# A change to a kernel

A Trainium2 kernel in raw Bass. Each change is traced through the code before it is run; then its result is given, and at the end why.

## The inputs

From the reference program:

~~~python
D_MODEL = 1024
BATCH = 1
SEQ = 1024
DEPTH = 1
N_MIXERS = 2
POOL_EXPAND = 2
D_POOL = POOL_EXPAND * D_MODEL
POOL_WINDOWS = (2, 4, 8, 16)
N_POOL_GROUPS = len(POOL_WINDOWS)
POOL_GROUP = D_POOL // N_POOL_GROUPS
HEAD_DIM = 64
N_HEADS = D_MODEL // HEAD_DIM
N_KV = 4
HPG = N_HEADS // N_KV
D_ATT = N_HEADS * HEAD_DIM
D_KV = N_KV * HEAD_DIM
N_BRANCH = 3
CMP_BLOCK = 32
CMP_STRIDE = 16
CMP_HIDDEN = 4 * HEAD_DIM
SEL_BLOCK = 64
SEL_TOPN = 8
WINDOW = 256
Q_BLOCK = 64
NSA_SPLITS = (D_ATT, D_KV, D_KV, D_KV, D_KV, D_KV, D_KV, D_ATT, N_BRANCH * N_HEADS)
NSA_VALUE_SLOTS = (2, 4, 6)
D_NSA_IN = sum(NSA_SPLITS)
N_POOL_LAYERS = (DEPTH + N_MIXERS - 1) // N_MIXERS
N_NSA_LAYERS = DEPTH // N_MIXERS
DN_ALPHA = (2.0 * DEPTH) ** 0.25
DN_BETA = (8.0 * DEPTH) ** -0.25
LN_EPS = 1e-5
NEG_INF = -1e30
FORCE_SCORE = 1e9
DEPTH_2 = 2
GRID_W = 64
CTX_LEN = 256
N_HEADS_2 = D_MODEL // HEAD_DIM
A_KV_HEADS = 4
A_GROUPS = N_HEADS_2 // A_KV_HEADS
A_WINDOW = 128
A_BLOCK = 128
def setup_inputs(seed=0):
    out = dict(first_inputs(seed))
    for name, value in second_inputs(seed + 1).items():
        if name != "x":
            out[name + "_2"] = value
    return out
def setup_inputs(seed=0):
    import zlib
    import numpy as np
    out = dict(_drawn_inputs(seed))
    spreads = {}
    factors = {'ln_b': 2.734,
     'pool_scale': 79.561,
     'b_ada_2': 8.0,
     'a_sink_2': 44.691,
     'b_rel_bias_2': 4.474,
     'ctx_2': 2.864}
    for name, (base, spread) in spreads.items():
        noise = np.random.default_rng([zlib.crc32(name.encode()), seed]).standard_normal(out[name].shape)
        drawn = base * np.exp(spread * noise) if base else spread * noise
        out[name] = __import__('jax').numpy.asarray(drawn.astype(out[name].dtype))
    for name, factor in factors.items():
        out[name] = (out[name] * factor).astype(out[name].dtype)
    return out
~~~

## The kernel

This version passes the check below. Parts that the changes do not touch are left out, as marked.

~~~python
from collections import namedtuple
from contextlib import ExitStack
import numpy as np
import concourse.bass as bass
from concourse import mybir
F32 = mybir.dt.float32
F32R = mybir.dt.float32r
ALU = mybir.AluOpType
ACT = mybir.ActivationFunctionType
P = 128
D = 1024
S = 1024
C = 256
TC = S + C
KT = D // P
HALF = 512
UNIT = KT * P
HD = 64
HEADS = 16
PAIRS = HEADS // 2
Q_SCALE = HD ** -0.5
# ... lines 22 to 26 left out
SLOTS = 4
GROUPS = 4
# ... lines 29 to 48 left out
LAT_CHUNKS = [(0, HALF), (HALF, HALF)]
ALL_CHUNKS = LAT_CHUNKS + [(S, C)]
# ... lines 51 to 57 left out
GRID = 64
ROWS = S // GRID
# ... lines 60 to 62 left out
LAT_KEYS = KEY_ROWS * KEY_COLS
KEYS = LAT_KEYS + C
KEY_TILES = KEYS // P
TAB_R, TAB_C = 23, 63
TAB_RUN = TAB_R * TAB_C - (7 * TAB_C + 15)
# ... lines 68 to 74 stand in the diff
V_TILE, V_TURNS, V_TILES = (0, 3), (2, 3), (S // P + C // P, 18)
STAGED = PAIRS - 2
A_PLAN = [[("k", 0), ("q", 0), ("v", 0), ("g", 0), ("t", 0)], [("q", 1), ("g", 1)], [("q", 2), ("k", 1), ("g", 2)],
          [("q", 3), ("v", 1), ("g", 3)]] + [[("q", j), ("g", j)] for j in range(4, PAIRS)]
# ... lines 79 to 85 left out
Chunk = namedtuple("Chunk", "index kind pair n unit t0 tn k0 steps")
def lay_out(layer, unit, index):
    turns = ([(0, 4), (4, 4), (8, 2)], [(0, 4), (4, 4), (8, 4), (12, 4), (16, 2)])[layer]
    stages = []
    for stage in PLANS[layer]:
        row = []
        for kind, pair in stage:
            if kind == "t":
                row += [Chunk(0, kind, pair, n, None, t0, tn, 0, tn) for n, (t0, tn) in enumerate(turns)]
            else:
                spans = LAT_CHUNKS if layer == 1 and kind in "qg" else ALL_CHUNKS
                row += [Chunk(0, kind, pair, n, unit, t0, tn, 0, KT) for n, (t0, tn) in enumerate(spans)]
# ... lines 98 to 100 left out
        row.sort(key=lambda c: (c.kind, c.pair, c.n) == ("g", PAIRS - 1, 1))
        stages.append([c._replace(index=index + n) for n, c in enumerate(row)])
        index += len(row)
    return stages, index
def out_chunks(layer, unit, index):
    early, first = ((0, 2), (0, 1))[layer], ((0, 2), (0,))[layer]
    order = [(o, n) for o in range(2) for n in early] if layer == 0 else [(o, n) for n in early for o in range(2)]
    row = [("p", o, n, o, 0, KT - 1) for o, n in order] + [("o", 2, n, 2, 0, KT) for n in first]
    row += [("o", 2, 1, 2, 0, KT)]
    row += [("o", o, n, o, 0, KT) for o in range(3, KT) for n in first]
    row += [("o", o, 1, KT + i, 0, KT) for i, o in enumerate(OUT_AGAIN[layer])]
    return [Chunk(index + i, kind, o, n, unit + u, *ALL_CHUNKS[n], k0, steps) for i, (kind, o, n, u, k0, steps) in enumerate(row)]
def last_steps(layer):
    return [c._replace(index=4 * layer + i, kind="r", k0=KT - 1, steps=1) for i, c in enumerate(sorted(EARLY[layer], key=lambda c: c.pair))]
# ... lines 115 to 120 left out
STAGES, OUTS = (A_STAGES, B_STAGES), (AO_CHUNKS, BO_CHUNKS)
EARLY = tuple([c for c in row if c.kind == "p"] for row in OUTS)
# ... lines 123 to 127 left out
def residual_counts():
    place, count = {}, [0, 0]
    for groups in RES:
        for i, group in enumerate(groups):
# ... lines 132 to 137 left out
HI_COUNT = {c.index: n + 1 for n, c in enumerate(c for row in B_STAGES for c in row if c.kind in "qk")}
POOL_LOW = ((1, 3, 5), ())
LOW_COUNT = tuple(KT - 1 - len(POOL_LOW[layer]) + (3, 2)[layer] for layer in range(2))
GATE_COUNT = {c.index: n + 1 for n, c in enumerate(c for row in A_STAGES + B_STAGES for c in row if c.kind == "g")}
# ... lines 142 to 146 left out
def unit_ends():
    ends = {}
    for g in range(GROUPS):
        for u in range(L1_UNITS):
            last = ("u", u) if u < 4 else ("z", u - 4) if u < 8 else ("m", 2 * (u - 8) + 1) if u < 10 else ("y", 2 * (u - 10) + 1)
            ends[g * L1_UNITS + u] = l1_chunk(g, *last, 0 if g == GROUPS - 1 and u >= 10 else 1) + 1
    for u in range(4):
        ends[GROUPS * L1_UNITS + u] = l1_chunk(GROUPS - 1, "y", 2 * u + 1, 1) + 1
    for row in A_STAGES + B_STAGES + [AO_CHUNKS, BO_CHUNKS]:
# ... lines 156 to 159 left out
def in_parts(row, parts):
    cost = [(c, k, c.tn * 0.00134 if c.kind != "t" else 0.11) for c in row for k in range(c.steps)]
    total, past = sum(t for _, _, t in cost), 0.0
    cut = [[] for _ in range(parts)]
    for c, k, t in cost:
        part = cut[min(parts - 1, int((past + t / 2) / total * parts))]
# ... lines 166 to 170 left out
    return cut
def early_parts(layer):
    a0, a1, b0, b1 = EARLY[layer]
    third = OUTS[layer][4]
# ... lines 175 to 181 stand in the diff
Y_FIRST = (((0, HALF), (S, C)), ((0, HALF),))
Y_LOADS = (16 * len(Y_FIRST[0]), 16 * (len(Y_FIRST[0]) + len(Y_FIRST[1])))
def ended(part):
    return [c for c, _, hi in part if hi == c.steps]
def rope_times(pair):
    parts, last = PARTS[0][pair], TILES[0] - 1
    times = {}
    for n, part in enumerate(parts):
        for c in ended(part):
            if c.kind in "qk" and c.n == 1:
                times[c.kind, c.pair] = tuple(min(n + d, last) for d in (1, 3, 4))
    return times
def rope_count(n):
# ... lines 195 to 202 left out
def build(nc, a):
    ctx = ExitStack()
    sems = {}
    def sem(name):
        sems[name] = ctx.enter_context(nc.semaphore(name))
        return sems[name]
    base = (nc.sbuf_base + 63) // 64 * 64
    at = [base]
    limit = nc.sbuf_usable_end
    def sb(name, shape, dt=F32, offset=None):
        size = 4 * int(np.prod(shape[1:]))
        size = (size + 31) // 32 * 32
        where = at[0] if offset is None else offset
        assert where + size <= limit, (name, where + size - limit)
        if offset is None:
            at[0] += size
        return nc.alloc_sbuf_tensor_at(name, shape, dt, offset=where)
    w_hi = sb("w_hi", [P, W_SLOTS, UNIT], F32R)
    w_lo_at = at[0]
    w_lo = sb("w_lo", [P, W_SLOTS, UNIT], F32R)
    w_raw = sb("w_raw", [P, W_SLOTS, UNIT], offset=w_lo_at)
    ident = sb("ident", [P, P])
# ... lines 225 to 231 left out
    corr = sb("corr", [P, GROUPS, PAD])
    stats = sb("stats", [P, ROW_SLOTS, 12])
    mean_var = sb("mean_var", [P, ROW_SLOTS, 2])
    neg_mean = sb("neg_mean", [P, ROW_SLOTS])
# ... lines 236 to 244 stand in the diff
    w_ada = sb("w_ada", [P, UNIT])
    act_at = at[0]
    act_buf = sb("act_buf", [P, KT, TC])
    region = at[0]
# ... lines 249 to 253 left out
    g_at = at[0]
# ... lines 255 to 259 left out
    def gate_tile(n):
        if n < 2:
            return sz01[:, n, :].rearrange("p (a b) -> p a b", b=C)
        return act_buf[:, 4 * (n - 2):4 * (n - 2) + 4, S:TC]
    at[0] = region
    u_hi = sb("u_hi", [P, KT, TC], F32R)
    u_lo_at = at[0]
    u_lo = sb("u_lo", [P, KT, TC], F32R)
    after_u = at[0]
    u_tmp = sb("u_tmp", [P, MOD_SLOTS, HALF], offset=after_u)
    x_hat = sb("x_hat", [P, 2, D], offset=after_u + 8192)
    res = sb("res", [P, 2, TC], offset=after_u + 16384)
# ... lines 272 to 274 left out
    at[0] = act_at
    a_y = [sb(f"a_y{n}", [P, TC]) for n in range(2)]
    prob_t = sb("prob_t", [P, 2, 2, KEY_TILES, P])
    logits = [sb(f"logits{n}", [P, KEYS + 2]) for n in range(SLOTS)]
    shared_end = at[0]
    av = [None, sb("a_v1", [P, TC // P, P])]
    a_mask = sb("a_mask", [P, 9 * P])
    assert at[0] <= region
# ... lines 283 to 286 left out
    y_all = sb("y_all", [P, KT, TC], offset=u_lo_at)
    def pair_of(name, length, *places):
        return [sb(f"{name}_{part}", [P, length], F32R, offset=where) for part, where in zip(("hi", "lo"), places)]
    def both(name, length, at0, at1):
        return [pair_of(f"{name}{n}", length, where, where + 4 * length) for n, where in enumerate((at0, at1))]
    aq = both("aq", TC, after_u, after_u + 8 * TC)
    at[0] = after_u + 16 * TC
    a_swap = sb("a_swap", [P, S])
    raw_q, raw_kv = sb("a_raw_q", [P, TC]), sb("a_raw_kv", [P, TC])
    ak_at = at[0]
    ak = both("ak", TC, ak_at, ak_at + 8 * TC)
    a_raw = {(kind, m): raw_kv for kind in "kv" for m in range(2)}
    a_raw["v", 0] = sb("a_raw_v0", [P, TC], offset=ak_at + 8 * TC)
    a_raw.update((("q", m), raw_q) for m in range(PAIRS))
    at[0] = ak_at + 16 * TC
    av[0] = sb("a_v0", [P, TC // P, P])
    rope_cos = sb("rope_cos", [P, S])
    rope_sin = sb("rope_sin", [P, S])
    bk1_at, bq1_at, bv0_at = after_u, after_u + 8 * TC, after_u + 8 * (TC + S)
    bv[0] = sb("b_v0", [P, 18, P], offset=bv0_at)
    bk0_at = bv0_at + 4 * 18 * P
    bk = both("bk", TC, bk0_at, bk1_at)
    bq = both("bq", S, bk0_at + 8 * TC, bq1_at)
    at[0] = bk0_at + 8 * (TC + S)
    early = (sb("early0", [P, 2, TC], offset=after_u), sb("early1", [P, 2, S], offset=bk0_at))
    b_vt = sb("b_vt", [P, 18 * P])
    bias = sb("bias", [P, 2, 2, KEYS])
    tab = [sb("tab0", [P, TAB_ROWS * TAB_C], offset=ada_at), sb("tab1", [P, TAB_ROWS * TAB_C])]
    psum = ctx.enter_context(nc.psum_tensor("psum", [P, 8 * HALF], F32))
    def bank(n, count=1):
        return psum[:, n * HALF:(n + count) * HALF]
    pj = [bank(6), bank(7)]
# ... lines 319 to 325 stand in the diff
    ada_products = bank(4, 2)
    residual = [nc.dram_tensor(f"residual{n}", [KT, P, TC if n == 0 else S], F32, kind="Internal").ap()
                for n in range(2)]
    staged = [nc.dram_tensor(f"staged{n}", [STAGED, P, TC if n == 0 else S], F32, kind="Internal").ap()
# ... lines 330 to 352 left out
    score_done, logit_done, prob_done = sem("score_done"), sem("logit_done"), sem("prob_done")
    rec_done, prob_scaled = sem("rec_done"), sem("prob_scaled")
# ... lines 355 to 362 left out
    block = ctx.enter_context(nc.Block())
# ... lines 364 to 374 left out
        return t[:, bass.ds(n, 1), lo:hi].rearrange("p a n -> p (a n)")
    def from_halves(ap):
        return ap.rearrange("p (h k n) -> p k h n", h=2, n=HD)
# ... lines 378 to 386 stand in the diff
            return P, [(P, (t - 1) * P, 2 * P), ctx], [t - 1, t, 8, 9], 5 * P
        return 0, [(0, (t - 1) * P, 3 * P), ctx], [t - 1, t, t + 1, 8, 9], 0
    def b_window(rows, half, cb):
        return rows.rearrange("p (r c) -> p r c", c=GRID)[:, 4 * half:4 * half + KEY_ROWS, KEY_COL[cb]:KEY_COL[cb] + KEY_COLS]
    def first_key(layer, t):
        return a_tile(t)[0] if layer == 0 else 0
    def turned_values(layer, pair, t, h):
        n, turns = 2 * (t - V_TILE[layer]) + h, V_TURNS[layer]
        there = (pair < PAIRS - 1 if layer == 1 else pair == 3) and 0 <= n < V_TILES[layer] // turns
# ... lines 396 to 404 stand in the diff
        pair, t = divmod(g - TILE0[layer], TILES[layer])
# ... lines 406 to 412 stand in the diff
        return ((ALL_CHUNKS[0], ALL_CHUNKS[2], ALL_CHUNKS[1]), LAT_CHUNKS)[layer]
    def mod_count(layer, ch):
        return len(MODS[0]) * layer + KT * (MOD_ORDER[layer].index(ch) + 1)
# ... lines 416 to 420 left out
    def _(sp):
# ... lines 422 to 436 left out
        for g in range(GROUPS):
            for u in range(L1_UNITS + (4 if g == GROUPS - 1 else 0)):
# ... lines 439 to 443 left out
                if g == GROUPS - 1 and u == 9:
                    sp.wait_ge(g_split, 8 * GROUPS)
                    sp.dma_start(act_buf[:, :, S:TC], a["ctx_t"]).then_inc(ctx_loaded, 16)
# ... lines 447 to 453 left out
        def store_y(layer, pair):
            sp.wait_ge(gated, TILE0[layer] + (pair + 1) * TILES[layer])
            buf = y_buf[layer][pair % 2]
            sp.dma_start(staged[layer][pair], buf[:, :]).then_inc(y_stored, 16)
        def load_y(layer, loaded, spans, chunks):
            sp.wait_ge(pj_done, chunks)
            sp.wait_ge(y_stored, 16 * STAGED * (layer + 1))
            for k in range(STAGED):
                for t0, tn in spans:
                    sp.dma_start(y_all[:, k, t0:t0 + tn], staged[layer][k, :, t0:t0 + tn]).then_inc(loaded[k], 16)
        def load_early(layer):
            sp.wait_ge(logit_done, STEP0[layer] + 2 * (PAIRS - 1) * TILES[layer])
# ... lines 466 to 474 left out
        def store_last():
            i = S // P - 1
            for h in range(2):
                half = slice(h * HALF, (h + 1) * HALF)
                sp.wait_ge(last_ready, h + 1)
                sp.dma_start(a["out"][i, :, half], out_tile[:, i % OUT_SLOTS, half]).then_inc(out_stored[i % OUT_SLOTS], 16)
        def load_out(layer):
            sp.wait_ge(logit_done, STEP0[layer] + 2 * PAIRS * TILES[layer])
            for n in range(2):
                load_res(layer, n)
            if layer == 1:
                sp.wait_ge(gated, TILE0[1] + PAIRS * TILES[1])
# ... lines 487 to 503 left out
        sp.dma_start(a_mask[:, :], a["a_mask"]).then_inc(mask_loaded, 16)
# ... lines 505 to 548 left out
    def _(pool):
        step = Chain(pool, pool_step)
# ... lines 551 to 597 left out
        def split_y(layer, *pairs):
            for k in pairs:
                if k < STAGED:
                    pool.wait_ge(y_loaded[k], Y_LOADS[layer])
                else:
                    pool.wait_ge(gated, TILE0[layer] + (k + 1) * TILES[layer])
# ... lines 604 to 608 left out
        def split_late(layer, *pairs):
            for k in pairs:
# ... lines 611 to 615 left out
                pool.tensor_copy(u_hi[:, k, HALF:S], src).then_inc(y_late_hi, 1)
                pool.wait_ge(y_late_hi, (KT - 1) * layer + k + 1)
                pool.tensor_tensor(u_lo[:, k, HALF:S], src, u_hi[:, k, HALF:S].bitcast(F32), ALU.subtract).then_inc(y_late, 1)
# ... lines 619 to 637 left out
        pool.wait_ge(gated, TILE0[1])
        pool.memset(bias[:, :, :, LAT_KEYS:KEYS], 0.0).then_inc(pool_step, 1)
# ... lines 640 to 651 left out
        def bias_tile(j, b):
# ... lines 653 to 655 left out
            r0, c0 = 11 - d, 31 - e
            for h in range(2):
                back, tile = LAST_BIAS_USE[b]
                pool.wait_ge(logit_done, (j - back) * B_STEPS + (STEP0[1] + 2 * tile + h + 1))
# ... lines 660 to 665 left out
                pool.tensor_tensor(dst, dst, rm, ALU.add).then_inc(bias_ready, 1)
# ... lines 667 to 699 left out
        def add_row(t):
            pool.wait_ge(out_scaled, t + 1)
            out = out_tile[:, t % OUT_SLOTS, :]
            pool.tensor_tensor(out, out, b_row[:, :], ALU.add).then_inc(out_ready, 1)
# ... lines 704 to 715 left out
    def _(pe):
# ... lines 717 to 721 left out
        def turn_tiles(out, source):
            for k in range(KT):
                for half in range(2):
                    r, c = slice(half * HD, (half + 1) * HD), half * HALF + k * HD
                    tr = pe.transpose(out[:, c:c + HD], source[k][r, :], ident[r, r])
# ... lines 727 to 738 left out
        def dense(c, unit, w0, xs, kts, h, low=None):
# ... lines 740 to 742 left out
            for k in range(kts):
# ... lines 744 to 746 left out
                mm = product(out, (w_hi[:, slot, w], w_lo[:, slot, w]), (xs[0][:, k, t], xs[1][:, k, t]), k == 0, k == kts - 1)
            mm.then_inc(pj_done, 1)
        def as_loaded():
            order = [(n, k) for k0 in (0, 3) for n in range(2) for k in range(k0, k0 + 3)] + [(n, k) for k in (6, 7) for n in range(2)]
            for n, k in order:
# ... lines 752 to 754 left out
                for h in range(2):
                    t = slice(h * HALF, (h + 1) * HALF)
                    mm = product((pj if n == 0 else ps_first)[h], (w_hi[:, n, w], w_lo[:, n, w]), (x_hi[:, k, t], x_lo[:, k, t]),
                                 k == 0, k == KT - 1)
                    if k == KT - 1:
                        mm.then_inc(pj_done, 1)
# ... lines 761 to 791 left out
        def work(layer, part):
            for c, lo, hi in part:
                out = pj[c.index % 2]
# ... lines 795 to 798 left out
                if c.kind == "t":
# ... lines 800 to 803 left out
                    for t in range(c.t0 + lo, c.t0 + hi):
                        mm = pe.transpose(out[:, (t - c.t0) * P:(t - c.t0 + 1) * P], rows[:, t * P:(t + 1) * P], ident[:, :])
                else:
                    slot = c.unit % W_SLOTS
                    for n in range(lo, hi):
                        k = c.k0 + n
                        w = slice(k * P, (k + 1) * P)
                        mm = product(out[:, 0:c.tn], (w_hi[:, slot, w], w_lo[:, slot, w]),
                                     (u_hi[:, k, c.t0:c.t0 + c.tn], u_lo[:, k, c.t0:c.t0 + c.tn]), n == 0, n == c.steps - 1)
                if hi == c.steps:
                    mm.then_inc(pj_done, 1)
        def scores(layer, g):
            pair, t, s = steps_of(layer, g)
            if s:
                pe.wait_ge(logit_done, s)
# ... lines 819 to 822 left out
                for c in CHUNKS[1]["q", pair] + CHUNKS[1]["k", pair]:
                    consumed(pe, c)
            (qh, ql), (kh, kl) = (aq[pair % 2], ak[pair // 4]) if layer == 0 else (bq[pair % 2], bk[pair % 2])
            if layer == 0:
# ... lines 827 to 840 stand in the diff
        def turn_probs(layer, g, h):
            pair, t, s = steps_of(layer, g)
            s += h
            pe.wait_ge(prob_scaled, s + 1)
# ... lines 845 to 856 stand in the diff
                for v in CHUNKS[layer]["v", pair + 1 if layer == 1 else 1]:
                    consumed(pe, v)
                for c, tile in enumerate(range(tiles.start, tiles.stop)):
                    for n in range(2):
                        r = slice(n * HD, (n + 1) * HD)
                        at = (key_tiles(layer, t) + c) * HD
                        tr = pe.transpose(ps_pt[n][:, at:at + HD], rows[r, tile * P:(tile + 1) * P], ident[r, r])
            tr.then_inc(pt_done, 1)
        def outputs(layer, g):
            pair, t, s = steps_of(layer, g)
            pe.wait_ge(pt_act, s + 2)
            pe.wait_ge(pt_dve, s + 2)
# ... lines 869 to 875 stand in the diff
            if t == 0 and pair == 0:
                for c in CHUNKS[layer]["t", 0]:
                    consumed(pe, c)
            if layer == 0:
                v, tiles = av[pair // 4], a_tile(t)[2]
# ... lines 881 to 890 stand in the diff
            ch = [t0 for t0, _ in ALL_CHUNKS].index(c.t0)
            if c.t0 in [d.t0 for d in row[:n]]:
                work(layer, [(c, lo, hi)])
# ... lines 894 to 897 left out
        def rest_of_start(layer, done):
            row = STAGES[layer][0]
            last_gate = [c for c in row if c.kind == "g"][-1]
            for n in range(done, len(row)):
                if row[n] is last_gate:
                    scores(layer, TILE0[layer])
# ... lines 904 to 945 left out
        def attention(layer):
            first, end = TILE0[layer], TILE0[layer] + PAIRS * TILES[layer]
            for g in range(first, end):
                pair, t, _ = steps_of(layer, g)
# ... lines 950 to 952 left out
                if pair == PAIRS - 1:
                    if t == 3:
                        pe.wait_ge(gated, g - 1)
                    for part in PARTS[layer][pair][t]:
# ... lines 957 to 978 left out
        def last_step(layer, c):
# ... lines 980 to 982 left out
            product(bank(c.index % 4)[:, 0:c.tn], (w_hi[:, slot, w], w_lo[:, slot, w]),
                    (u_hi[:, c.k0, c.t0:c.t0 + c.tn], u_lo[:, c.k0, c.t0:c.t0 + c.tn]), True, True).then_inc(last_done, 1)
        def output_projection(layer):
            n = len(EARLY[layer])
            third = OUTS[layer][n:n + (2, 1)[layer]]
# ... lines 988 to 1024 left out
    def _(act):
# ... lines 1026 to 1035 left out
        for k in range(KT):
            act.wait_ge(x_loaded[k], 16)
            act.activation(x_hi[:, k, :], act_buf[:, k, 0:S], ACT.Copy).then_inc(x_hi_done, 1)
# ... lines 1039 to 1041 left out
        for g in range(GROUPS):
            for i in range(4):
# ... lines 1044 to 1047 left out
                for h in range(2):
                    wait_chunk(l1_chunk(g, "u", i, h))
                    src, signal = (ps_first[h], u_first) if g == 0 and i == 1 else (pj[h], pj_free[h])
                    act.activation(u_pad[i % 2][:, PAD + h * HALF:PAD + (h + 1) * HALF], src, ACT.Copy).then_inc(signal, 1)
                for k in range(2 * i, 2 * i + 2) if g == 0 else ():
                    act.wait_ge(x_split, k + 1)
                    act.activation(act_buf[:, k, 0:S], act_buf[:, k, 0:S], ACT.Copy, scale=ALPHA_1).then_inc(x_scaled, 1)
            for i in range(4):
                for h in range(2):
                    wait_chunk(l1_chunk(g, "z", i, h))
                    act.activation(gate_tile(i)[:, 2 * h:2 * h + 2, :], pj[h].rearrange("p (a b) -> p a b", b=C),
                                   ACT.Silu).then_inc(pj_free[h], 1)
            for n in range(8):
                i, h = n // 2, n % 2
                after(act, pj_free[h], l1_chunk(g, "m", i, h) // 2 + 1)
                act.activation(g_hi[:, i, h * HALF:(h + 1) * HALF].rearrange("p (a b) -> p a b", b=C),
                               gate_tile(i)[:, 2 * h:2 * h + 2, :], ACT.Copy).then_inc(g_hi_done, 1)
        def modulate(layer, ch, *ks):
            t0, tn = ALL_CHUNKS[ch]
            q = 6 * layer + (2 if ch == 2 else 0)
            for k in ks:
# ... lines 1069 to 1073 left out
                act.activation(u_tmp[:, n % MOD_SLOTS, 0:tn], x, ACT.Identity, scale=f, bias=o)
                act.activation(u_hi[:, k, t0:t0 + tn], x, ACT.Identity, scale=f, bias=o).then_inc(mod_done, 1)
        def store_columns(ln, i, settle=False):
            n, t = LN0[ln] + i, LN_TILES[ln][i]
            act.wait_ge(ln_back, n + 1)
            act.activation(act_buf[:, :, t * P:(t + 1) * P].rearrange("p k (h n) -> p k h n", n=HD), from_halves(ps_back),
                           ACT.Copy).then_inc(ln_stored, 1)
            if settle:
                act.wait_ge(ln_stored, n + 1)
        def normalise(n, scaled):
# ... lines 1084 to 1087 left out
            act.activation(by_halves(x_hat[:, n % 2, :]), from_halves(ps_rows[s]), ACT.Identity, scale=rstd[:, s:s + 1],
                           bias=neg_mean[:, s:s + 1]).then_inc(ln_norm, 1)
        def take(layer, c):
            span, src = slice(c.t0, c.t0 + c.tn), pj[c.index % 2][:, 0:c.tn]
# ... lines 1092 to 1094 left out
            if c.kind == "g":
# ... lines 1096 to 1100 left out
                act.activation(y[:, span], src, ACT.Tanh, scale=0.5).then_inc(gate_tanh, 1)
            elif layer == 0:
# ... lines 1103 to 1107 left out
                act.activation(raw[:, span], src, ACT.Copy, scale=Q_SCALE if c.kind == "q" else 1.0).then_inc(
                    pj_free[c.index % 2], 1)
            elif c.kind == "q":
                hi = bq[c.pair % 2][0]
                act.activation(hi[:, span].rearrange("p (b r c) -> p b r c", b=4, r=8),
                               src.rearrange("p (r b c) -> p b r c", b=4, r=8), ACT.Copy).then_inc(b_hi_done, 1)
            elif c.kind == "k":
                act.activation(bk[c.pair % 2][0][:, span], src, ACT.Copy, scale=Q_SCALE).then_inc(b_hi_done, 1)
            else:
                if c.n == 0 and c.pair == 1:
                    act.wait_ge(pj_done, CHUNKS[1]["t", 0][-1].index + 1)
                elif c.n == 0 and c.pair:
                    act.wait_ge(pt_done, STEP0[1] + 2 * ((c.pair - 2) * TILES[1] + V_TILE[1]) + V_TILES[1] // V_TURNS[1])
                if c.n < 2:
                    for cb in range(4):
                        dst = b_vt[:, cb * HALF + c.n * C:cb * HALF + (c.n + 1) * C].rearrange("p (r c) -> p r c", c=KEY_COLS)
                        ins = act.activation(dst, src.rearrange("p (r c) -> p r c", c=GRID)[
                            :, :, KEY_COL[cb]:KEY_COL[cb] + KEY_COLS], ACT.Copy)
                else:
                    ins = act.activation(b_vt[:, 16 * P:18 * P], src, ACT.Copy)
                ins.then_inc(pj_free[c.index % 2], 1)
        def probs(layer, g, h):
            pair, t, s = steps_of(layer, g)
# ... lines 1131 to 1144 stand in the diff
            act.wait_ge(pt_done, s + h + 1)
            if g >= 2:
                act.wait_ge(pv_done, g - 1)
            tiles = turned_values(layer, pair, t, h)
            if tiles is not None:
                v = bv[(pair + 1) % 2] if layer == 1 else av[1]
                act.activation(v[:, tiles, 0:HD], ps_pt[0][:, n * HD:(n + V_TURNS[layer]) * HD].rearrange(
                    "p (t d) -> p t d", d=HD), ACT.Copy)
            act.activation(prob_t[:, g % 2, h, 0:n, 0:HD], ps_pt[0][:, 0:n * HD].rearrange("p (t q) -> p t q", q=HD),
                           ACT.Copy).then_inc(pt_act, 1)
        def first_probs(layer):
            for h in range(2):
                probs(layer, TILE0[layer], h)
            for h in range(2):
                divide(layer, TILE0[layer], h)
        def high_rows(kind):
            act.wait_ge(rope_added, "kq".index(kind) + 1)
            act.activation((aq if kind == "q" else ak)[0][0][:, :], a_raw[kind, 0][:, :], ACT.Copy).then_inc(rows_hi, 1)
# ... lines 1163 to 1207 left out
        def attention(layer):
            first, end = TILE0[layer], TILE0[layer] + PAIRS * TILES[layer]
            for g in range(first, end):
                pair, t, _ = steps_of(layer, g)
                more = g + 1 < end
                if g > first:
# ... lines 1214 to 1219 left out
                for c in ended(PARTS[layer][pair][t]):
# ... lines 1221 to 1224 left out
        def split_last(layer):
            act.wait_ge(gated, TILE0[layer] + PAIRS * TILES[layer])
            for t0, tn in y_spans(layer):
                act.activation(u_hi[:, KT - 1, t0:t0 + tn], y_buf[layer][(KT - 1) % 2][:, t0:t0 + tn], ACT.Copy).then_inc(y_hi_done, 1)
        def normalise_last(i):
# ... lines 1230 to 1233 left out
            act.activation(by_halves(x_hat[:, i % 2, :]), from_halves(ps_rows[place]), ACT.Identity, scale=rstd[:, place:place + 1],
                           bias=neg_mean[:, place:place + 1]).then_inc(ln_norm, 1)
# ... lines 1236 to 1261 left out
    def _(dve):
        step = Chain(dve, dve_step)
# ... lines 1264 to 1303 left out
        def factors():
            after(dve, ada_done, ADA_UNITS)
            for layer, g, b in ((0, ln_g1, ln_b1), (1, ln_g2, ln_b2)):
                n, q = 24 * layer, 6 * layer
                for who in range(2):
                    shift, scale = ada[:, n:n + KT, who], ada[:, n + KT:n + 2 * KT, who]
# ... lines 1310 to 1327 left out
        def add_y(g, o, h):
            wait_chunk(l1_chunk(g, "y", o, h))
            y, l = act_buf[:, o, h * HALF:(h + 1) * HALF], l1_chunk(g, "y", o, h) % 2
            dve.tensor_tensor(y, pj[l], y, ALU.add).then_inc(pj_free[l], 1)
        for g in range(GROUPS):
            last, ada0 = g == GROUPS - 1, L1_UNITS * g
# ... lines 1334 to 1365 left out
        def statistics(n):
# ... lines 1367 to 1371 left out
            dve.tensor_scalar(var_eps[:, s:s + 1], mean_var[:, s, 1:2], LN_EPS, None, ALU.add).then_inc(ln_var, 1)
# ... lines 1373 to 1393 left out
        def normalise_last(i):
# ... lines 1395 to 1404 left out
            for h in range(2):
                half = slice(h * HALF, (h + 1) * HALF)
                step(dve.tensor_tensor(out[:, half], x_hat[:, place, half], g_row[:, half], ALU.mult))
                dve.tensor_tensor(out[:, half], out[:, half], b_row[:, half], ALU.add).then_inc(last_ready, 1)
# ... lines 1409 to 1414 left out
        def by_cosine(kind, pair):
            raw = a_raw[kind, pair]
            dve.wait_ge(rope_loaded, 16 * 2)
            step(dve.tensor_tensor(raw[:, 0:S], raw[:, 0:S], rope_cos[:, :], ALU.mult))
        def add_rope(kind, pair):
            raw = a_raw[kind, pair]
            dve.wait_ge(rope_scaled, rope_count(ROPES.index((kind, pair))))
            ins = dve.tensor_tensor(raw[:, 0:S], raw[:, 0:S], a_swap[:, :], ALU.add)
# ... lines 1423 to 1425 left out
            else:
                step(ins)
# ... lines 1428 to 1432 left out
        def split_rows(kind, pair):
# ... lines 1434 to 1436 left out
            step(dve.tensor_copy(hi[:, :], raw[:, :]))
            dve.tensor_tensor(lo[:, :], raw[:, :], hi[:, :].bitcast(F32), ALU.subtract).then_inc(
                q_split if kind == "q" else k_split, 1)
        def rope_due(pair, n):
            for part, (turn, add, split) in rope_times(pair).items():
                if n == turn:
                    turn_rope(*part)
                if n == add:
# ... lines 1445 to 1447 left out
        def take(layer, c):
            span, src, free = slice(c.t0, c.t0 + c.tn), pj[c.index % 2][:, 0:c.tn], pj_free[c.index % 2]
            if c.kind == "p":
                residual_sum(layer, c)
            elif c.kind == "t":
                dve.wait_ge(pj_done, c.index + 1)
                v = av[c.pair] if layer == 0 else bv[c.pair % 2]
                dve.tensor_copy(v[:, c.t0:c.t0 + c.tn, :], pj[c.index % 2][:, 0:c.tn * P].rearrange(
                    "p (t n) -> p t n", n=P)).then_inc(free, 1)
            elif c.kind == "g":
                dve.wait_ge(gate_tanh, GATE_COUNT[c.index])
                y = y_buf[layer][c.pair % 2][:, span]
                dve.scalar_tensor_tensor(y, y, 1.0, src, ALU.add, ALU.mult).then_inc(free, 1)
# ... lines 1461 to 1469 left out
        def logit(layer, g, h):
            pair, t, s = steps_of(layer, g)
            s += h
            n, c0 = s % SLOTS, first_key(layer, t)
            if s >= SLOTS:
# ... lines 1475 to 1495 stand in the diff
            dve.wait_ge(pt_done, s + h + 1)
            if g >= 2:
                dve.wait_ge(pv_done, g - 1)
            tiles = turned_values(layer, pair, t, h)
            if tiles is not None:
                v = bv[(pair + 1) % 2] if layer == 1 else av[1]
                dve.tensor_copy(v[:, tiles, HD:P], ps_pt[1][:, n * HD:(n + V_TURNS[layer]) * HD].rearrange(
                    "p (t d) -> p t d", d=HD))
            dve.tensor_copy(prob_t[:, g % 2, h, 0:n, HD:P], ps_pt[1][:, 0:n * HD].rearrange("p (t q) -> p t q", q=HD)).then_inc(pt_dve, 1)
        def gate_output(layer, g):
            pair, t, _ = steps_of(layer, g)
# ... lines 1507 to 1512 left out
        def low_y(layer, k, n=0):
# ... lines 1514 to 1518 left out
        def rest_of_start(layer, n):
            row = STAGES[layer][0]
            last_gate = [c for c in row if c.kind == "g"][-1]
            for c in row[n:]:
                if c is last_gate:
                    dve.wait_ge(res_stored, 16 * (3 + 2 * layer))
                    if layer == 0:
                        dve.wait_ge(mask_loaded, 16)
# ... lines 1527 to 1533 stand in the diff
                    by_cosine(c.kind, c.pair)
                    if c.kind == "q":
                        low_rows("k")
# ... lines 1537 to 1539 left out
        def start_a():
            low_part(0, 0, 1, 2, 3)
            for n, lows in enumerate(((4,), (5,), (6, 7), ())):
# ... lines 1543 to 1561 left out
        def attention(layer):
            first, end = TILE0[layer], TILE0[layer] + PAIRS * TILES[layer]
            for g in range(first, end):
                pair, t, _ = steps_of(layer, g)
                more = g + 1 < end
                if g > first:
                    take_probs(layer, g - 1, 1)
                if more:
                    logit(layer, g + 1, 0)
# ... lines 1571 to 1578 stand in the diff
                        low_y(layer, k)
                if layer == 0:
                    rope_due(pair, t)
                for c in ended(PARTS[layer][pair][t]):
                    take(layer, c)
                if g > first:
# ... lines 1585 to 1589 left out
        def residual_sum(layer, c):
            o, span = c.pair, slice(c.t0, c.t0 + c.tn)
            add = out = early[layer][:, o % 2, span]
# ... lines 1593 to 1596 left out
            if c.kind == "o":
                place, count = RES_PLACE[c.index]
                dve.wait_ge(res_loaded[place], count)
                add = res[:, place, span]
            g = ada[:, 24 * layer + 16 + o, c.n // 2:c.n // 2 + 1]
            if c.kind == "r":
                dve.wait_ge(last_done, c.index + 1)
                dve.scalar_tensor_tensor(out, bank(c.index % 4)[:, 0:c.tn], g, add, ALU.mult, ALU.add)
                return
            dve.wait_ge(pj_done, c.index + 1)
            dve.scalar_tensor_tensor(out, pj[c.index % 2][:, 0:c.tn], g, add, ALU.mult, ALU.add).then_inc(pj_free[c.index % 2], 1)
        def output_sums(layer):
            dve.wait_ge(y_split, sum(LOW_COUNT[:layer + 1]))
            n = len(EARLY[layer])
            third = OUTS[layer][n:n + (2, 1)[layer]]
            for c in LAST[layer][:2] + third + LAST[layer][2:]:
                residual_sum(layer, c)
            for c in OUTS[layer][n + len(third):-len(AGAIN[layer])]:
                residual_sum(layer, c)
            for i, c in enumerate(AGAIN[layer]):
# ... lines 1617 to 1691 left out
def shape_tables():
# ... lines 1693 to 1698 left out
    for half in range(2):
        first = np.clip(8 * half + rr - 4, 0, ROWS - 8)[:, None]
# ... lines 1701 to 1703 left out
    for kind, cb in enumerate((0, 1, 3)):
        first = np.clip(cb * 16 + qq - 8, 0, GRID - 16)[:, None]
# ... lines 1706 to 1709 left out
    before, behind = (np.where(seen, 0, MASKED) for seen in (col[None] >= p[:, None], col[None] <= p[:, None]))
    a_mask = np.zeros((P, 9, P))
    a_mask[:, 0], a_mask[:, 2], a_mask[:, 5] = before, behind, before
    a_mask = a_mask.reshape(P, 9 * P)
# ... lines 1714 to 1746 left out
~~~

## The check

Each version is built for the chip and then run in the instruction-level simulator with its race detector on. The run must end, and the outputs must be finite and agree with the reference within bounds. A version can fail by a data race, a semaphore race, a deadlock, NaN or inf, wrong values, a read of memory that it has not written, or a refusal by the build. The simulator fills memory that was never written with NaN and refuses most reads of bytes that still belong to an earlier tile. The race detector takes semaphore waits and drains, with what follows from them, as order. Queue order serves between TensorE's matmuls and transposes, except in the row-tile case below; on another engine it does not order a compute instruction's write after an earlier compute instruction's read, whatever the distance. It also counts as data races, when nothing orders them, two engines on one PSUM bank and 32-partition quadrant, reads included; two matmuls from different row tiles of one tiling mode into one bank and quadrant; and two Pool instructions in which different Q7 cores both read or both write the same 16 partitions, the cores being counted from each operand's start partition. A wait on an engine's compute instruction covers its earlier compute instructions. Most reads of SBUF or PSUM bytes last written under another tensor's name are refused, padding included.

## Change 1, to the kernel above

~~~diff
--- before.py
+++ after.py
@@ -68,7 +68,8 @@
 TAB_ROWS = 16
 B_BUILDS = 6
 LAST_BIAS_USE = ((1, 6), (1, 7), (0, 0), (0, 2), (0, 3), (0, 4))
-TILES = (S // P + C // P, S // P)
+CTX_TILE = S // P
+TILES = (CTX_TILE + 1, S // P)
 TILE0 = (0, PAIRS * TILES[0])
 STEP0 = tuple(2 * t for t in TILE0)
 B_STEPS = 2 * TILES[1]
@@ -175,7 +176,7 @@
     late = STAGES[layer][-1][-1]
     parts = [[(late, 0, 3)], [(late, 3, 6)], [(late, 6, 8)]]
     parts += [[(a0, 0, 3), (a1, 0, 3)], [(a0, 3, 5), (a1, 3, 5)], [(a0, 5, 7), (a1, 5, 7)]]
-    return parts + ([[(b0, 0, 5)], [(b0, 5, 7), (b1, 0, 7)], [(third, 0, 4)], [(third, 4, 7)]],
+    return parts + ([[(b0, 0, 6)], [(b0, 6, 7), (b1, 0, 7), (third, 0, 2)], [(third, 2, 7)]],
                     [[(b0, 0, 4)], [(b0, 4, 7), (b1, 0, 7)]])[layer]
 PARTS = tuple([in_parts(row, TILES[layer]) for row in STAGES[layer][1:-1]] + [in_parts(STAGES[layer][-1][:-1], TILES[layer])]
               + [early_parts(layer)] for layer in range(2))
@@ -236,9 +237,9 @@
     rstd = sb("rstd", [P, ROW_SLOTS])
     var_eps = sb("var_eps", [P, ROW_SLOTS])
     minus_half = sb("minus_half", [P, 1])
-    neg_max = sb("neg_max", [P, SLOTS])
-    row_sum = sb("row_sum", [P, SLOTS])
-    row_rec = sb("row_rec", [P, SLOTS])
+    neg_max = sb("neg_max", [P, SLOTS, 2])
+    row_sum = sb("row_sum", [P, SLOTS, 2])
+    row_rec = sb("row_rec", [P, SLOTS, 2])
     row_mask = sb("row_mask", [P, 2, KEY_ROWS])
     col_mask = sb("col_mask", [P, 3, KEY_COLS])
     ada_at = at[0]
@@ -319,7 +320,6 @@
     ps_first = [bank(4), bank(5)]
     ps_score = [bank(0, 2), bank(2, 2)]
     ps_pt = [bank(4), bank(5)]
-    ps_out = bank(3)[:, HALF - P:HALF]
     ps_rows = [bank(2 * n, 2) for n in range(ROW_SLOTS)]
     ps_back = bank(4, 2)
     c_silu = [bank(2 * who, 2) for who in range(2)]
@@ -378,9 +378,9 @@
     def by_halves(ap):
         return ap.rearrange("p (k h n) -> p k h n", h=2, n=HD)
     def a_tile(t):
-        latent, ctx = KEYS - C, (KEYS - C, S, C)
-        if t >= S // P:
-            return latent, [ctx], [8, 9], 3 * P
+        ctx = (KEYS - C, S, C)
+        if t == CTX_TILE:
+            return P, [(P, S, C), ctx], [8, 9, 8, 9], 3 * P
         if t == 0:
             return P, [(P, 0, 2 * P), ctx], [0, 1, 8, 9], P
         if t == S // P - 1:
@@ -396,9 +396,12 @@
         return slice(n * turns, (n + 1) * turns) if there else None
     def out_bank(layer, g):
         aside = 0 <= g - (TILE0[layer] + (PAIRS - 1) * TILES[layer] - 1) < 3
-        return (pj[EARLY[layer][0].index % 2][:, 0:P], True) if aside else (ps_out, False)
+        wide = 2 * P if layer == 0 and (g - TILE0[0]) % TILES[0] == CTX_TILE else P
+        return (pj[EARLY[layer][0].index % 2][:, 0:wide], True) if aside else (bank(3)[:, HALF - wide:HALF], False)
+    def ctx_queries(layer, t):
+        return layer == 0 and t == CTX_TILE
     def score_column(layer, t, c):
-        return P + c - (first_key(layer, t) if layer == 0 and t >= S // P else 0)
+        return c - first_key(layer, t) if ctx_queries(layer, t) else P + c
     def key_tiles(layer, t):
         return (KEYS - first_key(layer, t)) // P
     def steps_of(layer, g):
@@ -406,7 +409,7 @@
         return pair, t, 2 * g
     def y_tile(layer, buf, t):
         if layer == 0:
-            return buf[:, t * P:(t + 1) * P]
+            return buf[:, t * P:(t + 1) * P] if t < CTX_TILE else buf[:, S:TC]
         half, cb = t // 4, t % 4
         return buf[:, half * HALF:(half + 1) * HALF].rearrange("p (r c) -> p r c", c=GRID)[:, :, cb * 16:(cb + 1) * 16]
     def y_spans(layer):
@@ -827,14 +830,14 @@
                 spans = [(c, n, lambda k, k0=k0, n=n: k[:, k0:k0 + n]) for c, k0, n in a_tile(t)[1]]
             else:
                 spans = [(0, LAT_KEYS, lambda k: b_window(k[:, 0:S], t // 4, t % 4)), (LAT_KEYS, C, lambda k: k[:, S:TC])]
-            for c, n, keys in spans:
-                at = score_column(layer, t, c)
+            for i, (c, n, keys) in enumerate(spans):
+                at, q0 = score_column(layer, t, c), (t + i if ctx_queries(layer, t) else t) * P
                 for m, (q, k) in enumerate(((qh, kh), (qh, kl), (ql, kh))):
                     for h in range(2):
                         r = slice(h * HD, (h + 1) * HD)
                         if m == 0 and h == 1 and at + n > HALF and g >= 3 and not out_bank(layer, g - 3)[1]:
                             pe.wait_ge(gated, g - 2)
-                        mm = pe.matmul(ps_score[h][:, at:at + n], q[r, t * P:(t + 1) * P], keys(k[r, :]),
+                        mm = pe.matmul(ps_score[h][:, at:at + n], q[r, q0:q0 + P], keys(k[r, :]),
                                        start=m == 0, stop=m == 2)
                         if m == 2 and c == KEYS - C:
                             mm.then_inc(score_done, 1)
@@ -845,12 +848,11 @@
             if s:
                 pe.wait_ge(pt_act, s)
                 pe.wait_ge(pt_dve, s)
-            c0 = first_key(layer, t)
             for c in range(key_tiles(layer, t)):
+                k0 = first_key(layer, t) + c * P - (1 if ctx_queries(layer, t) and c < 2 else 0)
                 for n in range(2):
                     r = slice(n * HD, (n + 1) * HD)
-                    tr = pe.transpose(ps_pt[n][:, c * HD:(c + 1) * HD], logits[s % SLOTS][r, c0 + c * P:c0 + (c + 1) * P],
-                                      ident[r, r])
+                    tr = pe.transpose(ps_pt[n][:, c * HD:(c + 1) * HD], logits[s % SLOTS][r, k0:k0 + P], ident[r, r])
             tiles = turned_values(layer, pair, t, h)
             if tiles is not None:
                 rows = b_vt if layer == 1 else a_raw["v", 1]
@@ -869,7 +871,7 @@
             if g:
                 pe.wait_ge(gated, g)
             out, aside = out_bank(layer, g)
-            if not aside and (layer == 1 or (t + 2) % TILES[0] < S // P):
+            if not aside and (layer == 1 or (t + 2) % TILES[0] != CTX_TILE):
                 pe.wait_ge(logit_done, min(s + 6, STEP0[layer] + 2 * PAIRS * TILES[layer]))
             elif t == TILES[layer] - 1:
                 after(pe, pj_free[EARLY[layer][0].index % 2], EARLY[layer][0].index // 2)
@@ -881,10 +883,12 @@
             else:
                 v, tiles = bv[pair % 2], [t % 4 * 4 + t // 4 + n for n in range(3)] + [16, 17]
             for c, tile in enumerate(tiles):
+                first, last, at = c == 0, c == len(tiles) - 1, 0
+                if ctx_queries(layer, t):
+                    first, last, at = c % 2 == 0, c % 2 == 1, c // 2 * P
                 for h in range(2):
                     r = slice(h * HD, (h + 1) * HD)
-                    mm = pe.matmul(out[r, :], v[:, tile, r], prob_t[:, g % 2, h, c, :], start=c == 0,
-                                   stop=c == len(tiles) - 1)
+                    mm = pe.matmul(out[r, at:at + P], v[:, tile, r], prob_t[:, g % 2, h, c, :], start=first, stop=last)
             mm.then_inc(pv_done, 1)
         def project(layer, row, n, lo=0, hi=KT):
             c = row[n]
@@ -1131,14 +1135,23 @@
             s += h
             act.wait_ge(logit_done, s + 1)
             c0, end, n, lg = first_key(layer, t), KEYS + 1 - layer, s % SLOTS, logits[s % SLOTS]
+            if ctx_queries(layer, t):
+                row = lg[:, c0 - 1:c0 + C]
+                act.activation(row, row, ACT.Exp, scale=-1.0, bias=neg_max[:, n, 1:2], accum_out=row_sum[:, n, 1:2])
+                c0 += C
             act.activation(lg[:, c0:end], lg[:, c0 + 1:end + 1], ACT.Exp, scale=-1.0,
-                           bias=neg_max[:, n:n + 1], accum_out=row_sum[:, n:n + 1]).then_inc(prob_done, 1)
+                           bias=neg_max[:, n, 0:1], accum_out=row_sum[:, n, 0:1]).then_inc(prob_done, 1)
         def divide(layer, g, h):
             pair, t, s = steps_of(layer, g)
             s += h
             act.wait_ge(rec_done, s + 1)
-            n, pr = s % SLOTS, logits[s % SLOTS][:, first_key(layer, t):KEYS]
-            act.activation(pr, pr, ACT.Copy, scale=row_rec[:, n:n + 1]).then_inc(prob_scaled, 1)
+            n, c0 = s % SLOTS, first_key(layer, t)
+            if ctx_queries(layer, t):
+                pr = logits[n][:, c0 - 1:c0 + C - 1]
+                act.activation(pr, pr, ACT.Copy, scale=row_rec[:, n, 1:2])
+                c0 += C
+            pr = logits[n][:, c0:KEYS]
+            act.activation(pr, pr, ACT.Copy, scale=row_rec[:, n, 0:1]).then_inc(prob_scaled, 1)
         def take_probs(layer, g, h):
             pair, t, s = steps_of(layer, g)
             n = key_tiles(layer, t)
@@ -1475,21 +1488,28 @@
                 dve.wait_ge(pt_done, s - SLOTS + 1)
             if layer == 0:
                 start, m0 = sink_neg[:, 2 * pair + h:2 * pair + h + 1], a_tile(t)[3]
-                add = a_mask[:, m0:m0 + KEYS - c0]
                 if t < 2:
                     step(dve.tensor_copy(logits[n][:, KEYS + 1:KEYS + 2], start))
+                if t == CTX_TILE:
+                    mid = c0 + C
+                    step(dve.tensor_copy(logits[n][:, mid - 1:mid], start))
+                    dve.wait_ge(score_done, s + 1)
+                    dve.tensor_tensor_reduce(logits[n][:, c0 - 1:mid - 1], ps_score[h][:, score_column(0, t, c0):score_column(0, t, mid)],
+                                             a_mask[:, m0:m0 + C], -1.0, start, ALU.add, ALU.min, neg_max[:, n, 1:2])
+                    c0 = mid
+                add = a_mask[:, m0:m0 + KEYS - c0]
             else:
                 b = 3 * (t // 4) + COL_TYPE[t % 4]
                 start, add = NO_MAX, bias[:, h, b % 2, :]
                 dve.wait_ge(bias_ready, pair * (2 * B_BUILDS) + (2 * b + h + 1))
             dve.wait_ge(score_done, s + 1)
             dve.tensor_tensor_reduce(logits[n][:, c0 + 1:KEYS + 1], ps_score[h][:, score_column(layer, t, c0):score_column(layer, t, KEYS)], add, -1.0,
-                                     start, ALU.add, ALU.min, neg_max[:, n:n + 1]).then_inc(logit_done, 1)
-        def invert(g, h):
+                                     start, ALU.add, ALU.min, neg_max[:, n, 0:1]).then_inc(logit_done, 1)
+        def invert(layer, g, h):
             s = 2 * g + h
             dve.wait_ge(prob_done, s + 1)
-            n = s % SLOTS
-            dve.reciprocal(row_rec[:, n:n + 1], row_sum[:, n:n + 1]).then_inc(rec_done, 1)
+            n, groups = s % SLOTS, 2 if ctx_queries(layer, steps_of(layer, g)[1]) else 1
+            dve.reciprocal(row_rec[:, n, 0:groups], row_sum[:, n, 0:groups]).then_inc(rec_done, 1)
         def take_probs(layer, g, h):
             pair, t, s = steps_of(layer, g)
             n = key_tiles(layer, t)
@@ -1527,7 +1547,7 @@
                     for h in range(2):
                         logit(layer, TILE0[layer], h)
                     for h in range(2):
-                        invert(TILE0[layer], h)
+                        invert(layer, TILE0[layer], h)
                 take(layer, c)
                 if layer == 0 and c.kind in "qk" and c.n == 1:
                     turn_rope(c.kind, c.pair)
@@ -1571,8 +1591,8 @@
                 take_probs(layer, g, 0)
                 if more:
                     logit(layer, g + 1, 1)
-                    invert(g + 1, 0)
-                    invert(g + 1, 1)
+                    invert(layer, g + 1, 0)
+                    invert(layer, g + 1, 1)
                 if pair == PAIRS - 1:
                     lows = ({1: (0,), 2: (2,), 3: (4,), 4: (6,)}, {1: (0,), 2: (1, 2), 3: (3, 4), 4: (5, 6)})[layer]
                     for k in lows.get(t, ()):
~~~

### Trace

1. The hunks in order.
 - `CTX_TILE = 8`; `TILES` goes from (10, 8) to (9, 8), so `TILE0[1]` is 72 and `STEP0[1]` is 144.
 - `early_parts(0)` shrinks from ten parts to nine, and `third` starts in part 7.
 - `neg_max`, `row_sum`, `row_rec` gain a second column per slot.
 - `ps_out` goes. `a_tile(8)` carries two spans over the context keys. `out_bank` is 256 wide for the context tile; `score_column` and `y_tile` follow.
 - `scores`, `turn_probs`, `outputs`, `probs`, `divide`, `logit` and `invert` treat tile 8 as two query groups.
 - The wait condition in `outputs` changes, and `invert` takes `layer`.

2. Layout of the context step. `outputs` for layer 1 uses five key tiles, so KEYS = 640, C = 256 and `KEYS - C` = 384. For t = 8, `first_key` is 128 and `key_tiles` is 4. The spans are (128, S, 256) and (384, S, 256); `score_column` gives 0 and 256, and `q0` gives 8·P and 9·P. Each head fills columns 0..511 of its first score bank. Does the second `start` spoil the first group? By the Trainium skill's PSUM page it clears written bits, not data, and all three products of span 0 are issued before span 1 begins, so nothing is lost. `if m == 2 and c == KEYS - C` increments once per head, on the second span. The count stays 2g + h + 1.

3. Logits and probabilities. `step(dve.tensor_copy(logits[n][:, mid - 1:mid], start))` puts the sink at 383. The first reduce fills 127..382 from score columns 0..255, the second 385..640 from 256..511. The masks are `a_mask[:, 384:640]` both times, tiles 3 and 4, which are zero. The exp of group 1 is in place over 127..383; group 2 reads 385..641 and writes 384..640. `divide` scales 127..382 and 384..639. `turn_probs` takes `k0` = 127, 255, 384, 512. All agree.

4. Is column 641 the right sink with nine tiles a pair, when a pair no longer always starts at slot 0? `if t < 2` writes slots 2,3 then 0,1 for pair 1 (s = 18..21), so all four are renewed, and slot parity still equals h. `logit_done`, `prob_done` and `prob_scaled` sit on the later instruction of each pair, and a wait covers the earlier one. `reciprocal` reads two sums, both written by the two `accum_out` operands.

5. `outputs` at t = 8: tiles [8, 9, 8, 9], `first` at c = 0 and 2, output columns 0..127 and 128..255. Group 1 ends before group 2 starts. `bank(3)[:, 256:512]` does not meet scores, which reach at most column 255 of that bank. The skipped wait is now for t = 6 only; the tile two ahead is the context tile, whose scores never enter bank 3. t = 7 and 8 wait for `s + 6`. Pair 6's tile 8 is aside, in `pj[...][:, 0:256]`, behind `after(pe, pj_free...)`. This holds.

6. `third` in part 7 shares the projection bank of `b0`, which ends in the same part. Can PE wait there for DVE's `take` of b0, while DVE needs a later PE instruction? DVE takes b0 after `take_probs(layer, g, 0)`, so it depends on whether `turn_probs(layer, g, 0)` precedes the work. Lines 950 to 952 and 957 to 978 are left out, so this stays open.

7. The shorter pair also shortens the rope schedule. `rope_times` now has `last` = 8 and sets turn, add and split at n+1, n+3, n+4, clamped. Is q of the next pair split before it is needed? DVE's iteration runs `logit(layer, g + 1, 0)` first and `rope_due(pair, t)` only later in the same iteration. At t = 8, g + 1 is tile 0 of the next pair. So the split of that pair's q has to fall at t ≤ 7.

8. A first trip: pair 0, stage [q1, g1]. Widths 512, 512, 256 twice make 2560 columns over 8 steps. The last step of q chunk 1 has its midpoint at 15.5·512 = 7936 of 20480, or 0.3875; times nine is 3.49, part 3. The times are 4, 6, 7. The split in iteration 7 precedes the logit in iteration 8. It closes there.

9. A middle trip: pair 1, stage [q2, k1, g2], 3840 columns. q ends at 7936/30720·9 = 2.3, so the split is at 6. k1 ends at (2304 − 32)/3840·9 = 5.3, part 5, times (6, 8, 8). k1 is first used through `ak[pair // 4]` at pair 4, so the clamp is harmless there.

10. The last trip: pair 6 uses `in_parts(STAGES[layer][-1][:-1], TILES[layer])`. The sort moves ("g", 7, 1) to the end and the slice drops it, leaving 512 + 512 + 256 + 512 + 256 = 2048 columns. q7's chunk 1 ends at 7936/16384 = 0.484. Times nine is 4.36, part 4; times ten it was 4.84, also part 4. The times are (5, 7, 8). With ten tiles the split came at 8 and the logit for pair 7 in iteration 9. With nine, the split comes at 8 and `logit` for pair 7, tile 0, also in iteration 8, ahead of it.

11. Following that iteration, g = 62 (6·9 + 8). DVE runs `take_probs(0, 61, 1)`, then `logit(0, 63, 0)`, which does `dve.wait_ge(score_done, 127)`. That score is pair 7's tile 0, reading `aq[1]`. Its rows for pair 7 are written by `split_rows("q", 7)`, DVE instructions ending in `q_split`, issued by `rope_due(6, 8)` further down the same queue. The wait of `scores` on `q_split` is in lines 819 to 822, left out, but the data dependence is fixed: either PE waits for `q_split` and DVE for the score, a cycle, or PE would read pair 5's rows. No other printed call splits q7. Lines 98 to 100 could reorder the row; with the printed order the part is 4.

12. Weighing. The context arithmetic, masks, sinks, banks and counts agree. The certain fault is the schedule: q7 is split in the last iteration of pair 6 after the DVE instruction that waits on scores needing it. This is met on every schedule, before the open place in step 6, which would also be a hang. The forecast is that the run stops with PE waiting on `q_split` and DVE on `score_done`.

Verdict before the run: it deadlocks (chance of passing: 14 in 100).

### Result

The version deadlocked.

~~~text
DeadlockException: Deadlock detected!
simulate(): machine quiescent with 19 timeline(s) still parked — deadlock:
  core 0 I-10150: parked on SemWait { wait: SyncWait { sync_type: semaphore, id: 152, ant_name: Some("q_split"), wait_mode: sem_ge_imm, wait_value: Some(8), wait_reg: None }, receive_overhead_ns: 12 }
  core 0 I-1151: parked on SemWait { wait: SyncWait { sync_type: semaphore, id: 169, ant_name: Some("y_loaded0"), wait_mode: sem_ge_imm, wait_value: Some(32), wait_reg: None }, receive_overhead_ns: 35 }
  core 0 I-19726: parked on SemWait { wait: SyncWait { sync_type: semaphore, id: 162, ant_name: Some("pt_done"), wait_mode: sem_ge_imm, wait_value: Some(125), wait_reg: None }, receive_overhead_ns: 4 }
  core 0 I-23577: parked on SemWait { wait: SyncWait { sync_type: semaphore, id: 157, ant_name: Some("score_done"), wait_mode: sem_ge_imm, wait_value: Some(127), wait_reg: None }, receive_overhead_ns: 7 }
[cut]
~~~

## Trying a fix

Steps 10 and 11 found this. `q_split` at 8 is PE waiting for pair 7's rows, `score_done` at 127 is DVE in `logit(0, 63, 0)`, ahead of `rope_due(6, 8)`. A repair must bring that split to tile 7; the clamp in `rope_times` is the place, for q alone.

~~~diff
--- before.py
+++ after.py
@@ -191,5 +191,5 @@
         for c in ended(part):
             if c.kind in "qk" and c.n == 1:
-                times[c.kind, c.pair] = tuple(min(n + d, last) for d in (1, 3, 4))
+                times[c.kind, c.pair] = tuple(min(n + d, last - (c.kind == "q")) for d in (1, 3, 4))
     return times
 def rope_count(n):
~~~

The times of q7 become (5, 7, 7), so `split_rows` is issued in iteration 7, before the logit of iteration 8. DVE had already passed the add, and the context chunk ends in part 5. The other q times stay, and k1 keeps its shared add and split tile. What remains is step 6: `third` starting in part 7 behind DVE's take of b0. The stalled `pt_done` wait fits `turn_probs` after `scores`, but its place before the work is only likely. Chance of passing: 72 in 100.

The patched version passed the check.

The run confirms that q7's split at tile 7 ends the deadlock, and that `third` in part 7 does not hang in the simulator; the patched version was not run on a chip. It cures the fault and adds no wait, but gives up the tile between q7's add and split. "`q_split` at 8 is PE waiting" reads in an engine: the message names none, and that wait stands in left-out lines. "Must bring that split to tile 7" is too strict: the cycle also goes away if the split, still after the add, is issued anywhere ahead of `logit(0, 63, 0)` in DVE's queue.

## Why change 1 failed

The rule comes from the code: a wait blocks its in-order queue, so an instruction that another engine needs before it can satisfy that wait must be issued ahead of it. With ten tiles the split fell at 8 and pair 7's first logit in iteration 9; that spare tile protected the unchanged `rope_times`. The Trainium skill calls VectorE's queue strict FIFO, so a chip would hang too (not run).

The trace in hindsight. Steps 7, 10 and 11 decided it, and their recount holds. The `q_split` wait stood in left-out lines 819 to 822, and the chunk order rested on left-out lines 98 to 100; the message shows that such a wait exists, without naming its engine, and fits the printed order. The doubt left open in step 6, PE against DVE over `third` and b0 in part 7, is settled for the simulator: the patched version keeps that arrangement and ends.

To carry over. When a change shortens a software-pipelined loop, recompute every step offset and its clamp against the iteration in which the next stage's first consumer waits, in queue order within that iteration; a clamp to the last iteration can fall behind that wait.
